# A change to a kernel

A Trainium2 kernel in Tile for eight cores. Each change is traced through the code before it is run; then its result is given, and at the end why.

## The inputs

From the reference program:

~~~python
D_MODEL = 2048
BATCH = 1
SEQ = 256
DEPTH = 2
N_A = DEPTH // 2
N_B = DEPTH - N_A
EXPAND = 2
D_INNER = EXPAND * D_MODEL
SSM_HEAD_DIM = 64
N_SSM_HEADS = D_INNER // SSM_HEAD_DIM
D_STATE = 128
N_GROUPS = 8
HEADS_PER_GROUP = N_SSM_HEADS // N_GROUPS
CONV_W = 4
CONV_DIM = D_INNER + 2 * N_GROUPS * D_STATE
IN_DIM = D_INNER + CONV_DIM + N_SSM_HEADS
CHUNK = 128
DIFF_HEAD_DIM = 64
N_DIFF_HEADS = D_MODEL // (2 * DIFF_HEAD_DIM)
Q_BLOCK = 128
NUM_BUCKETS = 32
MAX_DISTANCE = 128
D_FF = 4 * D_MODEL
NORM_EPS = 1e-6
kernel_name = "yoco_mamba2_diffattn_block"
~~~

The reference program's inputs, by name, type and shape, before any split over the cores:

~~~text
x: bfloat16 [1, 256, 2048]
a_in_proj: bfloat16 [1, 2048, 10304]
a_conv_w: bfloat16 [1, 4, 6144]
a_conv_b: bfloat16 [1, 6144]
a_dt_bias: bfloat16 [1, 64]
a_A_log: bfloat16 [1, 64]
a_D: bfloat16 [1, 64]
a_gate_norm_w: bfloat16 [1, 4096]
a_out_proj: bfloat16 [1, 4096, 2048]
kv_norm_w: bfloat16 [2048]
w_k: bfloat16 [2048, 2048]
w_v: bfloat16 [2048, 2048]
rel_bias: bfloat16 [32, 16]
b_w_q: bfloat16 [1, 2048, 2048]
b_lambda_q1: bfloat16 [1, 64]
b_lambda_k1: bfloat16 [1, 64]
b_lambda_q2: bfloat16 [1, 64]
b_lambda_k2: bfloat16 [1, 64]
b_subln_w: bfloat16 [1, 128]
b_out_proj: bfloat16 [1, 2048, 2048]
norm_pre_mix: bfloat16 [2, 2048]
norm_post_mix: bfloat16 [2, 2048]
norm_pre_mlp: bfloat16 [2, 2048]
norm_post_mlp: bfloat16 [2, 2048]
mlp_w1: bfloat16 [2, 2048, 8192]
mlp_w2: bfloat16 [2, 8192, 2048]
~~~

## The kernel

This version passes the check below. Parts that the changes do not touch are left out, as marked.

~~~python
import math
import ml_dtypes
import numpy as np
import concourse.bass as bass
import concourse.tile as tile
from concourse import mybir
BF = mybir.dt.bfloat16
F32 = mybir.dt.float32
ALU = mybir.AluOpType
ACT = mybir.ActivationFunctionType
AX = mybir.AxisListType
PSUM = bass.MemoryType.PSUM
DRAM = bass.MemoryType.DRAM
G = [list(range(8))]
EIGHT = ("core_a", "core_b", "hbm")
D = 2048
LAMBDA_INIT = 0.8 - 0.6 * math.exp(-0.3)
NEG = -1.0e30
def input_shard_spec():
    return {
        "a_dt_bias": (None, EIGHT),
        "a_A_log": (None, EIGHT),
# ... lines 23 to 33 left out
def _bucket(dist):
    n = np.maximum(dist, 0)
    nf = np.maximum(n, 1).astype(np.float32)
    large = 16 + (np.log(nf / np.float32(16)) / np.float32(math.log(8.0)) * np.float32(16)).astype(np.int32)
    return np.where(n < 16, n, np.minimum(large, 31))
# ... lines 39 to 43 left out
    after = (i[:, None] > i[None, :]).astype(np.float64)
# ... lines 45 to 54 left out
    same = (i[:, None] % 16 == i[None, :] % 16).astype(np.float32) / D
    return pack, np.concatenate([same, np.eye(128, dtype=np.float32), np.ones((128, 128), np.float32)], axis=1)
def kernel(tc, ins, outs):
    nc = tc.nc
    PE, V, S, P = nc.tensor, nc.vector, nc.scalar, nc.gpsimd
    out = outs[0]
    with (
        tc.tile_pool(name="w", bufs=26) as wp,
        tc.tile_pool(name="one", bufs=1) as one,
        tc.tile_pool(name="two", bufs=2) as two,
        tc.tile_pool(name="k1", bufs=12) as k1,
        tc.tile_pool(name="k2", bufs=8) as k2,
        tc.tile_pool(name="acc", bufs=3, space=PSUM) as acc,
        tc.tile_pool(name="zp", bufs=1, space=PSUM) as zp,
        tc.tile_pool(name="aux", bufs=4, space=PSUM) as aux,
        tc.tile_pool(name="dr", bufs=1, space=DRAM) as dr,
        tc.manual_schedule(engines={mybir.EngineType.PE, mybir.EngineType.DVE, mybir.EngineType.Activation, mybir.EngineType.Pool}),
    ):
        x_tok = [two.tile([128, D], BF, name="x_tok", tag="slots") for _ in range(2)]
        x = ins["x"][0]
        rows0 = one.tile([16, 128], BF, name="rows0")
        pk_np, fk_np = _constants()
        pk = one.tile([128, pk_np.shape[1]], BF, name="pk")
        same_t = one.tile([128, 128], F32, name="same_t")
        pk_d = nc.inline_tensor(pk_np, name="pk_c")
        ident, perm, upto, after, spread = (pk[:, 128 * n : 128 * n + 128] for n in range(5))
        hot = pk[0:33, 640:1152]
        same = same_t[:]
        rows = one.tile([128, 128], BF, name="rows")
        V.memset(rows[:], 0.0)
        def vec_rows(ap):
            return ap.rearrange("(j p) -> j p", p=128)
        def x_load(eng, c, h):
            eng.dma_start(out=x_tok[c][:, 1024 * h : 1024 * h + 1024], in_=x[128 * c : 128 * c + 128, 1024 * h : 1024 * h + 1024])
        x_load(nc.sync, 0, 0)
        half = one.tile([128, 8], F32, name="half")
        V.memset(half[:], -0.5)
        warm = one.tile([128, 8], F32, name="warm")
        S.activation(warm[:], half[:], ACT.Square)
        nc.scalar.dma_start(out=pk[:, 0:128], in_=pk_d[:, 0:128])
        nc.sync.dma_start(out=rows0[:], in_=ins["norm_pre_mix"][0].rearrange("(j p) -> j p", p=128))
        x_load(nc.scalar, 0, 1)
        x_load(nc.scalar, 1, 0)
        x_load(nc.scalar, 1, 1)
        hp = one.tile([128, 3, 8], BF, name="hp")
        pid = nc.sync.partition_id()
        gpid = nc.gpsimd.partition_id()
        cw = ins["a_conv_w"][0]
        cb = ins["a_conv_b"][0]
        for t in range(4):
            P.dma_start(out=rows[80 + 4 * t : 84 + 4 * t, :], in_=vec_rows(cw[t, bass.ds(gpid * 512, 512)]))
        P.dma_start(out=rows[96:100, :], in_=cw[:, bass.ds(gpid * 128 + 4096, 128)])
        P.dma_start(out=rows[100:104, :], in_=cw[:, bass.ds(gpid * 128 + 5120, 128)])
        win = ins["a_in_proj"][0].rearrange("(k p) n -> p k n", p=128)
        last_loads = []
        def load(dst, src, window):
            ins_ = nc.sync.dma_start(out=dst, in_=src)
            last_loads.append(ins_)
            if gate_on[0] is not None:
                tc.add_manual_dep(
                    ins_.ins,
                    gate_on[0].ins.name,
                    mybir.DependencyInfo(mybir.DependencyClass.Sync, mybir.DependencyReason.DATA),
                    reason="loads after the attention exchanges",
                )
            if len(last_loads) > window:
                tc.add_manual_dep(
                    ins_.ins,
                    last_loads[-window - 1].ins.name,
                    mybir.DependencyInfo(mybir.DependencyClass.Sync, mybir.DependencyReason.DATA),
                    reason="bounded load queue",
                )
        n_tiles = []
        gate_on = [None]
        handed = [None, None, None]
        def wt(shape, src):
            t = wp.tile([128] + shape, BF, tag="wt")
            n_tiles.append(t)
            w = 3
            if len(n_tiles) <= 15:
                load(t[:], src, 3)
            elif len(shape) == 1:
                h = shape[0] // 2
                load(t[:, 0:h], src[:, 0:h], w)
                load(t[:, h:], src[:, h:], w)
            else:
                h = shape[0] // 2
                load(t[:, 0:h, :], src[:, 0:h, :], w)
                load(t[:, h:, :], src[:, h:, :], w)
            return t
        P.dma_start(out=rows[104:108, :], in_=vec_rows(cb[bass.ds(gpid * 512, 512)]))
        P.dma_start(out=rows[108:109, :], in_=vec_rows(cb[bass.ds(gpid * 128 + 4096, 128)]))
        P.dma_start(out=rows[109:110, :], in_=vec_rows(cb[bass.ds(gpid * 128 + 5120, 128)]))
        wX = []
        for n in range(4):
            wX.append(wt([4, 512], win[:, 4 * n : 4 * n + 4, bass.ds(pid * 512 + 4096, 512)]))
            if n == 2:
                nc.sync.dma_start(out=pk[:, 128:512], in_=pk_d[:, 128:512])
                for i, k in enumerate(("a_dt_bias", "a_A_log", "a_D")):
                    nc.sync.dma_start(out=hp[:, i, :], in_=ins[k][0].partition_broadcast(128))
        wdt = one.tile([128, 16, 8], BF, name="wdt")
        load(wdt[:], win[:, :, bass.ds(pid * 8 + 10240, 8)], 3)
        wB = wt([16, 128], win[:, :, bass.ds(pid * 128 + 8192, 128)])
        wC = wt([16, 128], win[:, :, bass.ds(pid * 128 + 9216, 128)])
        wZ = [wt([4, 512], win[:, 4 * n : 4 * n + 4, bass.ds(pid * 512, 512)]) for n in range(4)]
        def late_params():
            q = P
            q.dma_start(out=rows[110:114, :], in_=vec_rows(ins["a_gate_norm_w"][0]))
            q.dma_start(out=rows[16:32, :], in_=vec_rows(ins["norm_pre_mlp"][0]))
            q.dma_start(out=rows[32:48, :], in_=vec_rows(ins["norm_pre_mlp"][1]))
            q.dma_start(out=rows[48:64, :], in_=vec_rows(ins["norm_pre_mix"][1]))
            q.dma_start(out=rows[64:80, :], in_=vec_rows(ins["kv_norm_w"]))
            q.dma_start(out=rows[114:115, :], in_=vec_rows(ins["b_subln_w"][0]))
            q.dma_start(out=pk[:, 512:640], in_=pk_d[:, 512:640])
            q.dma_start(out=pk[0:33, 640:1152], in_=pk_d[0:33, 640:1152])
            q.dma_start(out=same_t[:], in_=nc.inline_tensor(fk_np, name="fk_c")[:, 0:128])
            for n, (k, l) in enumerate((("norm_post_mix", 0), ("norm_post_mlp", 0), ("norm_post_mix", 1), ("norm_post_mlp", 1))):
                q.dma_start(out=post8[:, n, :], in_=ins[k][l].rearrange("(q f) -> q f", q=8))
            for c in range(2):
                q.dma_start(
                    out=x_own[:, c, :],
                    in_=x[bass.ds(gpid * 16 + 128 * c, 16), :].rearrange("i (q f) -> q i f", q=8),
                )
            q.dma_start(out=relb[0:32, :], in_=ins["rel_bias"][:, :])
            for n, k in enumerate(("b_lambda_q1", "b_lambda_k1", "b_lambda_q2", "b_lambda_k2")):
                q.dma_start(out=lam_in[:, n, :], in_=ins[k][0].partition_broadcast(128))
        post8 = one.tile([8, 4, 256], BF, name="post8")
        lam_in = one.tile([128, 4, 64], BF, name="lam_in")
        relb = one.tile([33, 2], BF, name="relb")
        V.memset(relb[:], 1.0)
        h_own = [one.tile([128, 256], F32, name=f"h_own{c}") for c in range(2)]
        x_own = one.tile([128, 2, 256], BF, name="x_own")
        def col_tiles(ap, rows_, cols, total):
            v = ap.rearrange("(k p) n -> p k n", p=128)
            nk = v.shape[1]
            return {
                (h, n): wt([rows_, cols], v[:, rows_ * h : rows_ * h + rows_, cols * n : cols * n + cols])
                for n in range(total // cols)
                for h in range(nk // rows_)
            }
        tO = col_tiles(ins["a_out_proj"][0], 4, 512, D)
        def wO(k, n):
            return tO[k // 4, n][:, k % 4, :]
        def w1_tiles(l, t, js, hs=(0, 1)):
            v = ins["mlp_w1"][l].rearrange("(k p) n -> p k n", p=128)
            for j in js:
                for h in hs:
                    t[h, j] = wt([8, 256], v[:, 8 * h : 8 * h + 8, 256 * j : 256 * j + 256])
            return lambda kb, n: t[kb // 8, n // 2][:, kb % 8, 128 * (n % 2) : 128 * (n % 2) + 128]
        def w2_tiles(l, t, ns):
            v = ins["mlp_w2"][l].rearrange("(k p) n -> p k n", p=128)
            for n in ns:
                for h in range(2):
                    t[h, n] = wt([4, 512], v[:, 4 * h : 4 * h + 4, 512 * n : 512 * n + 512])
            return lambda k, n: t[k // 4, n][:, k % 4, :]
        w1a, w2a = w1_tiles(0, {}, range(4)), w2_tiles(0, {}, range(4))
        def proj_weights(ap):
            v = ap.rearrange("(k p) n -> p k n", p=128)
            return [wt([8, 256], v[:, 8 * n : 8 * n + 8, :]) for n in range(2)]
        wv = proj_weights(ins["w_v"])
        wk = proj_weights(ins["w_k"])
        wq = proj_weights(ins["b_w_q"][0])
        tO2 = col_tiles(ins["b_out_proj"][0], 2, 1024, D)
        def wo2(k, n):
            return tO2[0, n // 2][:, k, 512 * (n % 2) : 512 * (n % 2) + 512]
        t1b, t2b = {}, {}
        w1_tiles(1, t1b, range(2))
        ones_f = one.tile([128, 128], F32, name="ones_f")
        V.memset(ones_f[:], 1.0)
        pcol = one.tile([128, 128], F32, name="pcol")
        raw = one.tile([128, 6, 259], BF, name="raw")
        V.memset(raw[:, :, 0:3], 0.0)
        def rsqrt(dst, src):
            P.tensor_tensor(dst, src, half[:, 0 : src.shape[1]], ALU.pow)
        def b8(ap, n):
            return ap.unsqueeze(2).broadcast_to([128, 8, n])
        pc_ps = aux.tile([128, 128], BF, tag="aux")
        PE.transpose(pc_ps[:, 0:16], rows0[:], ident[0:16, 0:16])
        V.tensor_copy(pcol[:, 0:16], pc_ps[:, 0:16])
        ident_f = one.tile([128, 128], F32, name="ident_f")
        xsq = two.tile([128, D], BF, name="xsq", tag="send")
        ss_x = one.tile([128, 2], F32, name="ss_x")
        hpf = one.tile([128, 3, 8], F32, name="hpf")
        negA = one.tile([128, 8], F32, name="negA")
        uTh = [two.tile([128, 8, 256], BF, name="uT", tag="every", bufs=4) for _ in range(2)]
        def uT(kb, tok=slice(0, 256)):
            return uTh[kb // 8][:, kb % 8, tok]
        for c in range(2):
            for g in range(4):
                ps = (aux if g % 2 else acc).tile([128, 4, 128], BF, tag="aux" if g % 2 else "acc")
                for j in range(4):
                    kb = 4 * g + j
                    PE.transpose(ps[:, j, :], x_tok[c][:, 128 * kb : 128 * kb + 128], ident)
                if g == 3 or (g == 1 and c == 1):
                    for j in range(4):
                        kb = 4 * g + j
                        S.mul(uT(kb, slice(128 * c, 128 * c + 128)), ps[:, j, :], pcol[:, kb : kb + 1])
                else:
                    V.tensor_tensor(
                        uTh[g // 2][:, 4 * (g % 2) : 4 * (g % 2) + 4, 128 * c : 128 * c + 128],
                        ps[:],
                        pcol[:, 4 * g : 4 * g + 4].unsqueeze(2).broadcast_to([128, 4, 128]),
                        ALU.mult,
                    )
        for c in range(2):
            S.activation(xsq[:], x_tok[c][:], ACT.Square, accum_out=ss_x[:, c : c + 1])
        V.tensor_copy(ident_f[:], ident)
        xps = [(zp if n == 3 else acc).tile([128, 512], F32, name="xps", tag="z" if n == 3 else "acc") for n in range(4)]
        def x_block(n):
            for c in range(2):
                for kb in range(4 * n, 4 * n + 4):
                    for ct in range(4):
                        PE.matmul(
                            xps[ct][:, 128 * c : 128 * c + 128],
                            lhsT=wX[n][:, kb % 4, 128 * ct : 128 * ct + 128],
                            rhs=uT(kb, slice(128 * c, 128 * c + 128)),
                            start=kb == 0 and c == 0,
                            stop=kb == 15 and c == 1,
                        )
        x_block(0)
        x_block(1)
        pc2 = aux.tile([128, 46], BF, tag="aux")
        PE.transpose(pc2[:], rows[64:110, :], ident[64:110, 64:110])
        V.tensor_scalar(ss_x[:], ss_x[:], 1.0 / D, 1e-6, ALU.mult, ALU.add)
        rs_x = one.tile([128, 2], F32, name="rs_x")
        rsqrt(rs_x[:], ss_x[:])
        V.tensor_copy(pcol[:, 80:110], pc2[:, 16:46])
        cdiag = one.tile([128, 24, 128], BF, name="cdiag")
        def make_cdiag(eng, lo, hi):
            eng.tensor_tensor(
                cdiag[:, lo:hi, :],
                ident.unsqueeze(1).broadcast_to([128, hi - lo, 128]),
                pcol[:, 80 + lo : 80 + hi].unsqueeze(2).broadcast_to([128, hi - lo, 128]),
                ALU.mult,
            )
        make_cdiag(V, 0, 8)
        make_cdiag(P, 8, 16)
        make_cdiag(P, 16, 24)
        dgs = []
        for c in range(2):
            dg = k1.tile([128, 128], F32, name="dg", tag="k1")
            V.tensor_scalar(dg[:], ident_f[:], rs_x[:, c : c + 1], None, ALU.mult)
            dgs.append(dg)
        V.tensor_copy(hpf[:], hp[:])
        S.activation(negA[:], hpf[:, 1, :], ACT.Exp)
        V.tensor_scalar(negA[:], negA[:], -1.0, None, ALU.mult)
        x_block(2)
        rs_ps = aux.tile([128, 256], F32, tag="aux")
        for c in range(2):
            PE.matmul(rs_ps[:, 128 * c : 128 * c + 128], lhsT=ones_f[:], rhs=dgs[c][:], start=True, stop=True)
        rs_bc = one.tile([128, 256], F32, name="rs_bc")
        V.tensor_copy(rs_bc[:], rs_ps[:])
        x_block(3)
        xbc = one.tile([128, 6, 256], BF, name="xbc")
        def tap_col(ct, t):
            return 4 * t + ct if ct < 4 else 4 * ct + t
        def conv_raw(ct, ps):
            V.tensor_tensor(raw[:, ct, 3:259], ps[:, 0:256], rs_bc[:], ALU.mult)
        def conv_pe(ct):
            cv = aux.tile([128, 256], F32, tag="aux")
            for t in range(4):
                PE.matmul(cv[:], lhsT=cdiag[:, tap_col(ct, t), :], rhs=raw[:, ct, t : t + 256], start=t == 0, stop=t == 3)
            S.activation(xbc[:, ct, :], cv[:], ACT.Silu, bias=pcol[:, 104 + ct : 105 + ct])
        for ct in range(4):
            conv_raw(ct, xps[ct])
        dt_ps = aux.tile([128, 2, 8], F32, tag="aux")
# ... lines 321 to 323 left out
        dtv = one.tile([128, 2, 8], F32, name="dtv")
        dta = one.tile([128, 2, 8], F32, name="dta")
# ... lines 326 to 331 left out
        av = one.tile([128, 2, 8], F32, name="av")
        ah = one.tile([128, 2, 8], BF, name="ah")
        al = one.tile([128, 2, 8], BF, name="al")
# ... lines 335 to 338 left out
        R = [None] * 4
        def make_R(c, eng):
            for n, a in enumerate((ah, al)):
                r = k2.tile([128, 8, 128], BF, name="R", tag="k2")
                eng.tensor_tensor(r[:], upto.unsqueeze(1).broadcast_to([128, 8, 128]), b8(a[:, c, :], 128), ALU.mult)
                R[2 * c + n] = r
        def decay(c):
            sm = aux.tile([128, 2, 8], F32, tag="aux")
# ... lines 347 to 349 left out
            ecum = two.tile([128, 2, 8], F32, name="ecum")
            E = k2.tile([128, 8, 128], BF, name="E", tag="k2")
            for hf in range(2):
                ps = aux.tile([128, 4, 128], F32, tag="aux")
# ... lines 354 to 358 left out
        def bc_proj(ct, w):
            ps = aux.tile([128, 256], F32, tag="aux")
            for kb in range(16):
                PE.matmul(ps[:], lhsT=w[:, kb, :], rhs=uT(kb), start=kb == 0, stop=kb == 15)
            conv_raw(ct, ps)
        dec = [None, None]
        MT = [None, None]
        cbms = [None, None]
        def cb_mask(c):
            tok = slice(128 * c, 128 * c + 128)
            cbp = aux.tile([128, 128], F32, tag="aux")
            PE.matmul(cbp[:], lhsT=xbc[:, 4, tok], rhs=xbc[:, 5, tok], start=True, stop=True)
            cbm = k1.tile([128, 128], BF, name="cbm", tag="k1")
            V.tensor_tensor(cbm[:], cbp[:], upto, ALU.mult)
            cbms[c] = cbm
        def mask_decay(c, eng):
            mt = k2.tile([128, 8, 128], BF, name="MT", tag="k2")
            eng.tensor_tensor(mt[:], dec[c][1][:], cbms[c][:].unsqueeze(1).broadcast_to([128, 8, 128]), ALU.mult)
            MT[c] = mt
        zps = [None, None]
        def z_block(c, kbs):
            for kb in kbs:
                if kb == 0:
                    zps[c] = (acc, zp)[c].tile([128, 512], F32, name="zps", tag=("acc", "z")[c])
                PE.matmul(
                    zps[c][:],
                    lhsT=uT(kb, slice(128 * c, 128 * c + 128)),
                    rhs=wZ[kb // 4][:, kb % 4, :],
                    start=kb == 0,
                    stop=kb == 15,
                )
        state = one.tile([128, 512], BF, name="state")
        ys = [None, None]
        xds = [None, None]
        def ssd_x(c):
            tok = slice(128 * c, 128 * c + 128)
            xt = aux.tile([128, 8, 64], BF, tag="aux")
            for ct in range(4):
                PE.transpose(xt[:, 2 * ct : 2 * ct + 2, :].rearrange("p a b -> p (a b)"), xbc[:, ct, tok], ident)
            xd = k1.tile([128, 8, 64], BF, name="xd", tag="k1")
            V.tensor_tensor(xd[:], xt[:], b8(dtv[:, c, :], 64), ALU.mult)
            xD = k1.tile([128, 8, 64], BF, name="xD", tag="k1")
            V.tensor_tensor(xD[:], xt[:], b8(hpf[:, 2, :], 64), ALU.mult)
            xds[c] = (xd, xD)
        def ssd_y(c):
            xd, xD = xds[c]
            y = acc.tile([128, 8, 64], F32, name="y", tag="acc")
            for r in range(8):
                PE.matmul(y[:, r, :], lhsT=MT[c][:, r, :], rhs=xd[:, r, :], start=r == 0, stop=False)
            PE.matmul(y[:], lhsT=ident, rhs=xD[:], start=False, stop=True)
            ys[c] = y
            if c == 0:
                ys[c] = k2.tile([128, 8, 64], F32, name="yy", tag="k2")
                S.copy(ys[c][:], y[:])
        bts = k1.tile([128, 128], BF, name="bts", tag="k1")
        xw = k1.tile([128, 8, 64], BF, name="xw", tag="k1")
        def state_in():
            bt = aux.tile([128, 128], BF, tag="aux")
            PE.transpose(bt[:], xbc[:, 4, 0:128], ident)
            S.copy(bts[:], bt[:])
            P.tensor_tensor(xw[:], xds[0][0][:], b8(dec[0][0][:, 1, :], 64), ALU.mult)
        def state_mm():
            st = aux.tile([128, 512], F32, tag="aux")
            PE.matmul(st[:], lhsT=bts[:], rhs=xw[:], start=True, stop=True)
            S.copy(state[:], st[:])
        def y_inter():
            yi = aux.tile([128, 8, 64], F32, tag="aux")
            PE.matmul(yi[:], lhsT=xbc[:, 5, 128:256], rhs=state[:], start=True, stop=True)
            yy = k2.tile([128, 8, 64], F32, name="yy", tag="k2")
            V.tensor_tensor(yy[:], yi[:], b8(dec[1][0][:, 0, :], 64), ALU.mult)
            V.tensor_tensor(yy[:], yy[:], ys[1][:], ALU.add)
            ys[1] = yy
        ggs = [None, None]
        def gate(c):
            sz = k2.tile([128, 512], F32, name="sz", tag="k2")
            gg = k1.tile([128, 512], BF, name="gg", tag="k1")
            S.activation(sz[:], zps[c][:], ACT.Silu, scale=rs_x[:, c : c + 1])
            V.tensor_tensor(gg[:], sz[:], ys[c][:].rearrange("p a b -> p (a b)"), ALU.mult)
            ggs[c] = gg
        def param_cols():
            pc3 = aux.tile([128, 128], BF, tag="aux")
            PE.transpose(pc3[:], rows[:], ident)
            V.tensor_copy(pcol[:, 16:80], pc3[:, 16:80])
            V.tensor_copy(pcol[:, 110:114], pc3[:, 110:114])
            V.tensor_scalar(pcol[:, 114:115], pc3[:, 114:115], 1.0 - LAMBDA_INIT, None, ALU.mult)
# ... lines 444 to 473 left out
        wpost = one.tile([128, 4, 256], BF, name="wpost")
        class Exchange:
            def __init__(self, n, pieces=0, split=False):
                self.outs = [two.tile([128, 8, 256], BF, name="every", tag="every", bufs=4)[:] for _ in range(n)]
# ... lines 478 to 482 left out
                if pieces:
                    self.slots = two.tile([128, 8, 256], BF, name="slots", tag="slots")
                    w = 128 // pieces
                    self.outs += [self.slots[w * k : w * k + w, :, :] for k in range(pieces)]
                self.block = tc.collective(
                    replica_groups=G,
                    shared_outs=whole + ([self.slots[:]] if pieces else []),
                    sems=len(self.outs),
                )
                self.cc = self.block.__enter__()
                self.inc = []
            def broadcast(self, src, **how):
                i = len(self.inc)
                self.inc.append(self.cc.remote_dma_broadcast_einops(self.outs[i], src, remote_sem=self.cc.sems[i], **how))
            def gather(self, mine):
                self.broadcast(mine, repeat="R p f -> S p R f")
            def scatter(self, send):
                k, w = len(self.inc) - self.n, D // self.pieces
                self.broadcast(
                    send[:, w * k : w * k + w],
                    rearrange="R (S i) (q f) -> S (q i) R f",
                    sizes=dict(q=8 // self.pieces),
                )
            def wait(self, i):
                self.cc.wait_inc(self.cc.sems[i], self.inc[i], acquire=[self.outs[i]])
                if i == len(self.outs) - 1:
                    self.block.__exit__(None, None, None)
                return self.outs[i]
            def received(self):
                for k in range(self.pieces):
                    self.wait(self.n + k)
                return self.slots
        shared = [None]
        def transposed_psum(src):
            ps = aux.tile([128, 2, 128], BF, tag="aux")
            for b in range(2):
                PE.transpose(ps[:, b, :], src[:, 128 * b : 128 * b + 128], ident)
            return ps
        def weighted(ps, wcol):
            mine = k1.tile([128, 256], BF, name="mine", tag="k1")
            handed[0] = V.tensor_tensor(
                mine[:].rearrange("p (b q i) -> p b q i", b=2, q=8),
                ps[:].rearrange("p b (q i) -> p b q i", q=8),
                pcol[:, wcol : wcol + 16].rearrange("p (q b) -> p b q", b=2).unsqueeze(3).broadcast_to([128, 2, 8, 16]),
                ALU.mult,
            )
            return mine
        epsv = [one.tile([128, 1], F32, name=f"epsv{c}") for c in range(2)]
        hms = [one.tile([128, 1], F32, name=f"hms{c}") for c in range(2)]
        every = [None, None]
        def exchange(c, slots, n, pe_sum, then):
            yield
            ss = two.tile([128, 4], F32, name="ss")
            sq = k1.tile([128, 256], BF, name="sq", tag="k1")
            mw = k1.tile([128, 256], F32, name="mw", tag="k1")
            if pe_sum:
                ms_ = []
                for h in range(2):
                    m = aux.tile([128, 128], F32, name="msum", tag="aux")
                    for r in range(8):
                        handed[1] = PE.matmul(
                            m[:], lhsT=ident, rhs=slots[:, r, 128 * h : 128 * h + 128], start=r == 0, stop=r == 7
                        )
                    ms_.append(m)
                for h in range(2):
                    S.activation(sq[:, 0:128], ms_[h][:], ACT.Square, accum_out=ss[:, 3 * h : 3 * h + 1])
                    V.tensor_tensor(mw[:, 128 * h : 128 * h + 128], ms_[h][:], wpost[:, n, 128 * h : 128 * h + 128], ALU.mult)
            else:
                m = k1.tile([128, 256], F32, name="m", tag="k1")
                V.tensor_reduce(m[:], slots[:].rearrange("p r f -> p f r"), AX.X, ALU.add)
                S.activation(sq[:], m[:], ACT.Square, accum_out=ss[:, 0:1])
                V.tensor_tensor(mw[:], m[:], wpost[:, n, :], ALU.mult)
            if then == "attn":
# ... lines 556 to 560 left out
            yield
            ag = Exchange(2, 2 if c == 1 else 0) if then == "attn" else Exchange(1, 0, then == "final")
            ncol = 3 if then == "attn" else 1
            ps = aux.tile([128, 3], F32, tag="aux")
            PE.matmul(ps[:, 0:ncol], lhsT=same, rhs=ss[:, 0:ncol], start=True, stop=not pe_sum)
            if pe_sum:
                PE.matmul(ps[:, 0:1], lhsT=same, rhs=ss[:, 3:4], start=False, stop=True)
            ms = two.tile([128, 1], F32, name="ms")
            V.tensor_scalar(ms[:], ps[:, 0:1], epsv[c][:] if n in (1, 3) else 1e-6, None, ALU.add)
            r = two.tile([128, 1], F32, name="rr", bufs=4)
            rsqrt(r[:], ms[:])
            hb = k1.tile([128, 256], BF, name="hb", tag="k1")
            if then == "attn":
# ... lines 574 to 577 left out
                ms2 = two.tile([128, 1], F32, name="ms2")
                V.tensor_scalar(ms2[:], hms[c][:], 0.0, 1e-6, ALU.max, ALU.add)
                r2 = two.tile([128, 1], F32, name="r2")
# ... lines 581 to 593 left out
                if c == 1:
                    shared[0] = ag
                else:
                    ag.wait(1)
                yield
# ... lines 599 to 602 left out
            if then == "final":
                for k in range(2):
                    ag.broadcast(hb[64 * k : 64 * k + 64, :], repeat="R (q i) f -> S (R i) (q f)", sizes=dict(q=4))
                for k in range(2):
                    w = slice(1024 * k, 1024 * k + 1024)
                    nc.sync.dma_start(out=out[0, 128 * c : 128 * c + 128, w], in_=ag.wait(k))
                yield
                return
            yield
            ps = transposed_psum(hb)
            ag.gather(weighted(ps, 16 if then == "mlp0" else 32)[:])
            every[c] = ag.wait(0)
            if then == "mlp1":
# ... lines 616 to 621 left out
            ps = aux.tile([128, 3], F32, tag="aux")
# ... lines 623 to 627 left out
        def square_mw(mw, ss):
            sq = k1.tile([128, 256], BF, name="sq", tag="k1")
            S.activation(sq[:], mw[:], ACT.Square, accum_out=ss[:, 2:3])
        def more_stats(c, mw, ss):
            hm = k1.tile([128, 256], BF, name="hm", tag="k1")
            V.tensor_tensor_reduce(hm[:], h_own[c][:], mw[:], 2.0, 0.0, ALU.mult, ALU.add, accum_out=ss[:, 1:2])
        def pre_hms(c, ps, col, ms):
            t = two.tile([128, 2], F32, name="hst")
            V.reciprocal(t[:, 1:2], ms[:])
            V.scalar_tensor_tensor(hms[c][:], ps[:, col + 1 : col + 2], t[:, 1:2], hms[c][:], ALU.mult, ALU.add)
            V.tensor_copy(t[:, 0:1], ps[:, col : col + 1])
            return t
        def new_hms(c, t, r):
            V.scalar_tensor_tensor(hms[c][:], t[:, 0:1], r[:], hms[c][:], ALU.mult, ALU.add)
        def ublk(ev, kb):
            b, q = kb % 2, kb // 2
            o = 16 * (8 * b + q)
            return ev[:, :, o : o + 16]
        sends = [None, None]
        def project_out(c, lhs, rhs, scale=None, pieces=1):
            send = two.tile([128, D], BF, name="send", tag="send")
            nk = len(lhs)
            blocks = ((0, 0, 512, S), (1, 0, 512, S if nk == 8 else V), (2, 0, 512, S), (3, 0, 256, S), (3, 256, 512, V))
            for n, lo, hi, eng in blocks:
                ps = acc.tile([128, 512], F32, tag="acc")
                for k in range(nk):
                    PE.matmul(ps[:, lo:hi], lhsT=lhs[k], rhs=rhs(k, n)[:, lo:hi], start=k == 0, stop=k == nk - 1)
                    if k % 2 == 1 and k != nk - 1 and (n < 3 or k % 4 == 3):
                        yield
                dst = send[:, 512 * n + lo : 512 * n + hi]
                if eng is V:
                    last = V.tensor_scalar(dst, ps[:, lo:hi], 1.0 if scale is None else scale, None, ALU.mult)
                else:
                    S.activation(dst, ps[:, lo:hi], ACT.Copy, scale=1.0 if scale is None else scale)
                if n == 1 and pieces == 2:
                    if shared[0] is None:
# ... lines 664 to 676 left out
        def ssd_gT(c):
            gg = ggs[c]
            gT = k1.tile([128, 4, 128], BF, name="gT", tag="k1")
            for h in range(2):
                gt = acc.tile([128, 2, 128], BF, tag="acc")
                for k in range(2):
                    PE.transpose(gt[:, k, :], gg[:, 256 * h + 128 * k : 256 * h + 128 * k + 128], ident)
                V.tensor_tensor(
                    gT[:, 2 * h : 2 * h + 2, :],
                    gt[:],
                    pcol[:, 110 + 2 * h : 112 + 2 * h].unsqueeze(2).broadcast_to([128, 2, 128]),
                    ALU.mult,
                )
            junk = k1.tile([128, 512], BF, name="junk", tag="k1")
            ss = two.tile([128, 1], F32, name="gss")
            S.activation(junk[:], gg[:], ACT.Square, accum_out=ss[:])
            V.tensor_scalar(ss[:], ss[:], 1.0 / 512, 1e-5, ALU.mult, ALU.add)
            rg = two.tile([128, 1], F32, name="rg")
            rsqrt(rg[:], ss[:])
            gTs[c] = (gT, rg)
        def ssd_out(c):
            gT, rg = gTs[c]
            return project_out(c, [gT[:, k, :] for k in range(4)], wO, rg[:])
        hTs = [None, None]
        def mlp_up(c, w1):
            hT = k2.tile([128, 8, 128], BF, name="hT", tag="k2")
            hTs[c] = hT
            ev = every[c]
            for hf in range(2):
                ps = acc.tile([128, 4, 128], F32, tag="acc")
                for j in range(4):
                    n = 4 * hf + j
                    for kb in range(16):
                        PE.matmul(
                            ps[:, j, :].rearrange("p (a b) -> p a b", a=8),
                            lhsT=w1(kb, n),
                            rhs=ublk(ev, kb),
                            start=kb == 0,
                            stop=kb == 15,
                        )
                        if kb == 7:
                            yield
                    if j < 3:
                        yield
                rl = k1.tile([128, 4, 128], BF, name="rl", tag="k1")
                S.activation(rl[:], ps[:], ACT.Relu)
                V.tensor_tensor(hT[:, 4 * hf : 4 * hf + 4, :], rl[:], rl[:], ALU.mult)
                yield
        def mlp_down(c, w2, pieces=1):
            hT = hTs[c]
            return project_out(c, [hT[:, n, :] for n in range(8)], w2, None, pieces)
        bias_m = one.tile([128, 2, 256], BF, name="bias_m")
        nlam = one.tile([128, 1], F32, name="nlam")
        def post_weights(ns):
            for n in ns:
                ps = aux.tile([128, 256], F32, tag="aux")
                PE.matmul(ps[:], lhsT=spread[0:8, :], rhs=post8[:, n, :], start=True, stop=True)
                S.copy(wpost[:, n, :], ps[:])
        def own_rows():
            st = two.tile([128, 2], F32, name="xst")
            for c in range(2):
                P.tensor_copy(h_own[c][:], x_own[:, c, :])
                sq = k1.tile([128, 256], BF, name="sq", tag="k1")
                S.activation(sq[:], x_own[:, c, :], ACT.Square, accum_out=st[:, c : c + 1])
            return st
        def own_stats(st):
            ps = aux.tile([128, 2], F32, tag="aux")
            PE.matmul(ps[:], lhsT=same, rhs=st[:], start=True, stop=True)
            for c in range(2):
                S.copy(hms[c][:], ps[:, c : c + 1])
        tvs = []
        tbs = []
        def attention_setup():
            for hd in range(2):
                ps = aux.tile([128, 512], F32, tag="aux")
                PE.matmul(ps[:], lhsT=relb[:, hd : hd + 1].broadcast_to([33, 128]), rhs=hot, start=True, stop=True)
                tb = k1.tile([128, 512], BF, name="tb", tag="k1")
                S.copy(tb[:], ps[:])
                tbs.append(tb)
        def attention_setup1():
            for hd in range(2):
                tv = dr.tile([128, 512], BF, name=f"tv{hd}")
                P.dma_start(out=tv[:], in_=tbs[hd][:])
                tvs.append(tv)
        def attention_setup2():
            for hd in range(2):
                t0 = tvs[hd][:]
                P.dma_start(out=bias_m[:, hd, :], in_=bass.AP(t0.tensor, t0.offset + 127, [[511, 128], [1, 256]]))
            lf = one.tile([128, 4, 64], F32, name="lf")
            P.tensor_copy(lf[:], lam_in[:])
            lj = one.tile([128, 64], F32, name="lj")
            ls = one.tile([128, 2], F32, name="ls")
            for n in range(2):
                V.tensor_tensor_reduce(lj[:], lf[:, 2 * n, :], lf[:, 2 * n + 1, :], 1.0, 0.0, ALU.mult, ALU.add, accum_out=ls[:, n : n + 1])
            S.activation(ls[:], ls[:], ACT.Exp)
            V.scalar_tensor_tensor(nlam[:], ls[:, 1:2], -LAMBDA_INIT, ls[:, 0:1], ALU.add, ALU.subtract)
        kT = one.tile([128, 2, 256], BF, name="kT")
        vt = one.tile([128, 2, 256], BF, name="vt")
        qTs = [None, None]
        def attn_proj(c):
            kv, u = every[c]
            tok = slice(128 * c, 128 * c + 128)
            qT = k1.tile([128, 2, 128], BF, name="qT", tag="k1")
            vT = k1.tile([128, 2, 128], BF, name="vT", tag="k1")
            qTs[c] = qT
            for dst, ws, ev, sc in ((kT[:, :, tok], wk, kv, 1.0), (qT[:], wq, u, 0.125), (vT[:], wv, kv, 1.0)):
                ps = acc.tile([128, 2, 128], F32, tag="acc")
                for hd in range(2):
                    for kb in range(16):
                        PE.matmul(
                            ps[:, hd, :].rearrange("p (a b) -> p a b", a=8),
                            lhsT=ws[kb // 8][:, kb % 8, 128 * hd : 128 * hd + 128],
                            rhs=ublk(ev, kb),
                            start=kb == 0,
                            stop=kb == 15,
                        )
                        if kb == 7:
                            yield
                    if hd == 0:
                        yield
                S.activation(dst, ps[:], ACT.Copy, scale=sc)
                yield
            vp = aux.tile([128, 2, 128], BF, tag="aux")
            for hd in range(2):
                PE.transpose(vp[:, hd, :], vT[:, hd, :], ident)
            S.copy(vt[:, c, :], vp[:].rearrange("p a b -> p (a b)"))
            yield
        def attn_core(c):
            qT = qTs[c]
            nk = 128 * (c + 1)
            E = k2.tile([128, 4, 256], BF, name="aE", tag="k2")
            mx = two.tile([128, 4], F32, name="mx")
            sm = two.tile([128, 4], F32, name="asm")
            rc = two.tile([128, 4], F32, name="arc")
            lgs = []
            for cc_ in range(2):
                lg = aux.tile([128, 2, 256], F32, name="lg", tag="aux")
                PE.matmul(lg[:, :, 0:nk], lhsT=ident, rhs=bias_m[:, :, 256 - nk : 256], start=True, stop=False)
                lgs.append(lg)
            yield
            for hd in range(2):
                for cc_ in range(2):
                    pr = slice(64 * cc_, 64 * cc_ + 64)
                    PE.matmul(lgs[cc_][:, hd, 0:nk], lhsT=qT[pr, hd, :], rhs=kT[pr, hd, 0:nk], start=False, stop=hd == 1)
            yield
            def top(cc_):
                V.tensor_reduce(mx[:, 2 * cc_ : 2 * cc_ + 2], lgs[cc_][:, :, 0:nk], AX.X, ALU.max, negate=True)
            def exps(n):
                hd, cc_ = n // 2, n % 2
                m = 2 * cc_ + hd
                S.activation(E[:, n, 0:nk], lgs[cc_][:, hd, 0:nk], ACT.Exp, bias=mx[:, m : m + 1], accum_out=sm[:, n : n + 1])
            top(0)
            if c == 0:
                top(1)
                for n in range(4):
                    exps(n)
            else:
                exps(0)
                exps(2)
# ... lines 836 to 841 left out
            def scales(hd):
                V.reciprocal(rc[:, 2 * hd : 2 * hd + 2], sm[:, 2 * hd : 2 * hd + 2])
                yield
                V.tensor_scalar(rc[:, 2 * hd + 1 : 2 * hd + 2], rc[:, 2 * hd + 1 : 2 * hd + 2], nlam[:], None, ALU.mult)
                a1 = k1.tile([128, 256], BF, name="a1", tag="k1")
                if c == 0 and hd == 0:
                    V.tensor_scalar(a1[:, 0:nk], E[:, 2 * hd, 0:nk], rc[:, 2 * hd : 2 * hd + 1], None, ALU.mult)
                else:
                    S.activation(a1[:, 0:nk], E[:, 2 * hd, 0:nk], ACT.Copy, scale=rc[:, 2 * hd : 2 * hd + 1])
                a1s.append(a1)
                yield
            def joined(hd):
                a1 = a1s[hd]
                V.scalar_tensor_tensor(a1[:, 0:nk], E[:, 2 * hd + 1, 0:nk], rc[:, 2 * hd + 1 : 2 * hd + 2], a1[:, 0:nk], ALU.mult, ALU.add)
# ... lines 856 to 865 left out
            o = acc.tile([128, 2, 128], F32, name="o", tag="acc")
            oj = k1.tile([128, 128], BF, name="oj", tag="k1")
            os_ = two.tile([128, 2], F32, name="os_")
            ro = two.tile([128, 2], F32, name="ro")
            on = k1.tile([128, 2, 128], BF, name="on", tag="k1")
            aTs = []
            for hd in range(2):
                tp = aux.tile([128, 2, 128], BF, tag="aux")
                for kc in range(c + 1):
                    PE.transpose(tp[:, kc, :], a1s[hd][:, 128 * kc : 128 * kc + 128], ident)
                aT = k1.tile([128, 2, 128], BF, name="aT", tag="k1")
                S.copy(aT[:, 0 : c + 1, :], tp[:, 0 : c + 1, :])
                aTs.append(aT)
                yield
            for hd in range(2):
                for kc in range(c + 1):
                    PE.matmul(o[:, hd, :], lhsT=aTs[hd][:, kc, :], rhs=vt[:, kc, 128 * hd : 128 * hd + 128], start=kc == 0, stop=kc == c)
            for hd in range(2):
                S.activation(oj[:], o[:, hd, :], ACT.Square, accum_out=os_[:, hd : hd + 1])
            V.tensor_scalar(os_[:], os_[:], 1.0 / 128, 1e-5, ALU.mult, ALU.add)
            rsqrt(ro[:], os_[:])
            oc = k1.tile([128, 2, 128], BF, name="oc", tag="k1")
# ... lines 888 to 892 left out
            tp = aux.tile([128, 2, 128], BF, tag="aux")
            for hd in range(2):
                PE.transpose(tp[:, hd, :], on[:, hd, :], ident)
            oT = k1.tile([128, 2, 128], BF, name="oT", tag="k1")
            S.mul(oT[:], tp[:], pcol[:, 114:115])
# ... lines 898 to 900 left out
        def attn_out(c):
            return project_out(c, [oTs[c][:, hd, :] for hd in range(2)], wo2, None, 2 if c == 0 else 1)
        def weave(main, side=None, plan=(), rest=True):
            plan = list(plan)
            u = 0
            for _ in main:
                u += 1
                while side is not None and plan and plan[0] <= u:
                    plan.pop(0)
                    next(side, None)
            if side is not None and rest:
                for _ in side:
                    pass
        def weave2(main, *sides):
            sides = [(g, list(p)) for g, p in sides]
            u = 0
            for _ in main:
                u += 1
                for g, p in sides:
                    while p and p[0] <= u:
                        p.pop(0)
                        next(g, None)
            for g, _ in sides:
                for _ in g:
                    pass
        def chain(*gens):
            for g in gens:
                yield from g()
        def keep_busy(n, cols=512):
            ps = aux.tile([128, cols], F32, name="busy", tag="aux")
            for _ in range(n):
                PE.matmul(ps[:], lhsT=ident, rhs=raw[:, 4:6, 0:256] if cols == 512 else ident, start=True, stop=True)
        def run(g):
            for _ in g:
                pass
        ssd_gT(0)
        z_block(1, range(4, 8))
        run(ssd_out(0))
        x1 = exchange(0, sends[0], 0, True, "mlp0")
        st = own_rows()
        post_weights((0,))
        ssd_y(1)
        y_inter()
        z_block(1, range(8, 16))
        gate(1)
        next(x1)
        next(x1)
        post_weights((1, 2, 3))
        ssd_gT(1)
        next(x1)
        attention_setup()
        weave(ssd_out(1), x1, (2,), rest=False)
        own_stats(st)
        def mlp0_setup():
            for n in range(16):
                if n == 0:
                    run(x1)
                if n == 4:
                    attention_setup1()
                if n == 15:
                    attention_setup2()
                yield
        def both(main, side):
            for _ in main:
                next(side, None)
                yield
        def steps(g, n):
            for _ in range(n):
                next(g, None)
        MLP_PLAN = (1, 7, 15, 18, 22)
        MLP_PLAN_A = (1, 7, 7, 13, 13, 13, 13, 14, 18, 18, 18)
        weave(
            both(chain(lambda: mlp_up(0, w1a), lambda: mlp_down(0, w2a)), mlp0_setup()),
            exchange(1, sends[1], 0, False, "mlp0"),
            MLP_PLAN,
        )
        weave(
            chain(lambda: mlp_up(1, w1a), lambda: mlp_down(1, w2a)),
            exchange(0, sends[0], 1, False, "attn"),
            MLP_PLAN_A,
        )
        x2 = exchange(1, sends[1], 1, True, "attn")
        gate_on[0] = handed[2]
        w1_tiles(1, t1b, range(2, 3))
        w1_tiles(1, t1b, range(3, 4), (0,))
        p0 = attn_proj(0)
        steps(p0, 8)
        c0 = attn_core(0)
        steps(c0, 3)
        steps(c0, 2)
        steps(c0, 1)
        steps(c0, 1)
        steps(x2, 2)
        steps(c0, 1)
        steps(x2, 1)
        steps(p0, 4)
        steps(c0, 2)
        steps(x2, 1)
        steps(p0, 1)
        steps(c0, 1)
        steps(x2, 2)
        steps(c0, 1)
        keep_busy(6)
        steps(x2, 2)
        steps(c0, 1)
        steps(x2, 2)
        run(c0)
        run(x2)
        p1 = attn_proj(1)
        run(attn_out(0))
        gate_on[0] = handed[2]
        w1b = w1_tiles(1, t1b, range(3, 4), (1,))
        w2_tiles(1, t2b, range(1))
        x3 = exchange(0, sends[0], 2, True, "mlp1")
        steps(p1, 5)
        steps(x3, 2)
        steps(p1, 2)
        steps(x3, 1)
        steps(p1, 1)
        steps(x3, 1)
        c1 = attn_core(1)
        steps(c1, 2)
        steps(x3, 1)
        gate_on[0] = handed[0]
        w2b = w2_tiles(1, t2b, range(1, 4))
        steps(c1, 1)
        steps(p1, 4)
        steps(c1, 1)
        steps(c1, 6)
        run(p1)
        steps(x3, 1)
        def late1():
            yield from c1
            yield from attn_out(1)
        def late2():
            yield from exchange(1, sends[1], 2, False, "mlp1")
        weave2(
            chain(lambda: mlp_up(0, w1b), lambda: mlp_down(0, w2b)),
            (late1(), (3, 4, 6, 9, 9, 10, 11, 12, 13, 14)),
            (x3, (6,)),
            (late2(), (16, 16, 24, 25, 27, 28, 31)),
        )
        weave(
            chain(lambda: mlp_up(1, w1b), lambda: mlp_down(1, w2b, 2)),
            exchange(0, sends[0], 3, False, "final"),
            MLP_PLAN,
        )
        weave(exchange(1, sends[1], 3, True, "final"))
~~~

## The check

Each version is built for the chip and then run in the instruction-level simulator with its race detector on. The run must end, and the outputs must be finite and agree with the reference within bounds. A version can fail by a data race, a semaphore race, a deadlock, NaN or inf, wrong values, a read of memory that it has not written, or a refusal by the build. The simulator fills memory that was never written with NaN and refuses most reads of bytes that still belong to an earlier tile. Tile gives a tile its slot at its first write; tiles of one tag take their slots in the order in which the code first writes them, while other ready work may be reordered; a deadlock over slots is found when the kernel is built.

## Change 1, to the kernel above

~~~diff
--- before.py
+++ after.py
@@ -92,10 +92,8 @@
         warm = one.tile([128, 8], F32, name="warm")
         S.activation(warm[:], half[:], ACT.Square)
         nc.scalar.dma_start(out=pk[:, 0:128], in_=pk_d[:, 0:128])
-        nc.sync.dma_start(out=rows0[:], in_=ins["norm_pre_mix"][0].rearrange("(j p) -> j p", p=128))
+        nc.scalar.dma_start(out=rows0[:], in_=ins["norm_pre_mix"][0].rearrange("(j p) -> j p", p=128))
         x_load(nc.scalar, 0, 1)
-        x_load(nc.scalar, 1, 0)
-        x_load(nc.scalar, 1, 1)
         hp = one.tile([128, 3, 8], BF, name="hp")
         pid = nc.sync.partition_id()
         gpid = nc.gpsimd.partition_id()
@@ -148,6 +146,9 @@
         wX = []
         for n in range(4):
             wX.append(wt([4, 512], win[:, 4 * n : 4 * n + 4, bass.ds(pid * 512 + 4096, 512)]))
+            if n == 0:
+                x_load(nc.sync, 1, 0)
+                x_load(nc.sync, 1, 1)
             if n == 2:
                 nc.sync.dma_start(out=pk[:, 128:512], in_=pk_d[:, 128:512])
                 for i, k in enumerate(("a_dt_bias", "a_A_log", "a_D")):
@@ -239,9 +240,9 @@
         uTh = [two.tile([128, 8, 256], BF, name="uT", tag="every", bufs=4) for _ in range(2)]
         def uT(kb, tok=slice(0, 256)):
             return uTh[kb // 8][:, kb % 8, tok]
-        for c in range(2):
+        def x_transposed(c):
             for g in range(4):
-                ps = (aux if g % 2 else acc).tile([128, 4, 128], BF, tag="aux" if g % 2 else "acc")
+                ps = (aux if g % 2 or c else acc).tile([128, 4, 128], BF, tag="aux" if g % 2 or c else "acc")
                 for j in range(4):
                     kb = 4 * g + j
                     PE.transpose(ps[:, j, :], x_tok[c][:, 128 * kb : 128 * kb + 128], ident)
@@ -256,12 +257,9 @@
                         pcol[:, 4 * g : 4 * g + 4].unsqueeze(2).broadcast_to([128, 4, 128]),
                         ALU.mult,
                     )
-        for c in range(2):
-            S.activation(xsq[:], x_tok[c][:], ACT.Square, accum_out=ss_x[:, c : c + 1])
-        V.tensor_copy(ident_f[:], ident)
         xps = [(zp if n == 3 else acc).tile([128, 512], F32, name="xps", tag="z" if n == 3 else "acc") for n in range(4)]
-        def x_block(n):
-            for c in range(2):
+        def x_block(n, cs=(0, 1)):
+            for c in cs:
                 for kb in range(4 * n, 4 * n + 4):
                     for ct in range(4):
                         PE.matmul(
@@ -271,7 +269,13 @@
                             start=kb == 0 and c == 0,
                             stop=kb == 15 and c == 1,
                         )
-        x_block(0)
+        x_transposed(0)
+        x_block(0, (0,))
+        x_transposed(1)
+        x_block(0, (1,))
+        for c in range(2):
+            S.activation(xsq[:], x_tok[c][:], ACT.Square, accum_out=ss_x[:, c : c + 1])
+        V.tensor_copy(ident_f[:], ident)
         x_block(1)
         pc2 = aux.tile([128, 46], BF, tag="aux")
         PE.transpose(pc2[:], rows[64:110, :], ident[64:110, 64:110])
@@ -799,7 +803,7 @@
             vp = aux.tile([128, 2, 128], BF, tag="aux")
             for hd in range(2):
                 PE.transpose(vp[:, hd, :], vT[:, hd, :], ident)
-            S.copy(vt[:, c, :], vp[:].rearrange("p a b -> p (a b)"))
+            (V.tensor_copy if c == 0 else S.copy)(vt[:, c, :], vp[:].rearrange("p a b -> p (a b)"))
             yield
         def attn_core(c):
             qT = qTs[c]
@@ -945,9 +949,9 @@
         gate(1)
         next(x1)
         next(x1)
+        next(x1)
         post_weights((1, 2, 3))
         ssd_gT(1)
-        next(x1)
         attention_setup()
         weave(ssd_out(1), x1, (2,), rest=False)
         own_stats(st)
@@ -1014,13 +1018,14 @@
         x3 = exchange(0, sends[0], 2, True, "mlp1")
         steps(p1, 5)
         steps(x3, 2)
+        steps(p1, 1)
+        steps(x3, 1)
         steps(p1, 2)
         steps(x3, 1)
-        steps(p1, 1)
+        c1 = attn_core(1)
+        steps(c1, 1)
         steps(x3, 1)
-        c1 = attn_core(1)
-        steps(c1, 2)
-        steps(x3, 1)
+        steps(c1, 1)
         gate_on[0] = handed[0]
         w2b = w2_tiles(1, t2b, range(1, 4))
         steps(c1, 1)
@@ -1036,7 +1041,7 @@
             yield from exchange(1, sends[1], 2, False, "mlp1")
         weave2(
             chain(lambda: mlp_up(0, w1b), lambda: mlp_down(0, w2b)),
-            (late1(), (3, 4, 6, 9, 9, 10, 11, 12, 13, 14)),
+            (late1(), (3, 4, 6, 9, 11, 12, 13, 14, 15, 15)),
             (x3, (6,)),
             (late2(), (16, 16, 24, 25, 27, 28, 31)),
         )
~~~

### Trace

1. Hunks in order.
 - rows0 load moves from `nc.sync` to `nc.scalar`. The two x_tok[1] halves move from `nc.scalar` to `nc.sync`, behind the first wX load.
 - The transpose loop becomes `x_transposed(c)`. For c = 1 all four `ps` tiles take tag "aux" instead of alternating acc and aux.
 - `x_block(n, cs)` is split for n = 0, with x_transposed(1) between the halves. The xsq/ss_x squares and the ident_f copy move after it.
 - The vt copy for c = 0 goes from ScalarE to VectorE (PSUM bf16 to SBUF bf16).
 - The third `next(x1)` runs before post_weights((1,2,3)) and ssd_gT(1).
 - The p1, x3 and c1 steps before `gate_on[0] = handed[0]` are regrouped.
 - late1's plan changes from (3,4,6,9,9,10,11,12,13,14) to (3,4,6,9,11,12,13,14,15,15).

2. Loads. x_tok[1] is first written by `x_load(nc.sync, 1, 0)`, which is traced before x_transposed(1), its first reader. Tag "slots" still sees x_tok[0] first and x_tok[1] second. Both x_loads bypass `load()`, so `last_loads` and its window of 3 are unchanged: the fourth gated load still waits on the first. Does an x load wait on something that waits on it? Its destination is a fresh slot with no earlier holder, so there is no slot wait to close a cycle. rows0 is read by `PE.transpose(pc_ps[:, 0:16], rows0[:], ...)`, traced later; the wait for the DMA's completion is generated from that dependency, whichever queue issues it. The Trainium skill's DMA page says that placing DMAs on one queue does not order their completion; nothing here relies on queue order, since each reader depends on its own load.

3. Slots of acc. The xps tiles are created before x_transposed(0), but take slots at first write, in x_block(0,(0,)). First writes: c=0 g=0 (acc slot 1), g=1 (aux), g=2 (acc slot 2), g=3 (aux); then xps[0], xps[1], xps[2] in acc and xps[3] in z. xps[0] takes slot 3. xps[1] and xps[2] need g0 and g2 released; their readers are the `V.tensor_tensor` multiplies, traced before x_block. Now acc and z are fully held by xps until conv_raw. Could x_transposed(1) then need acc? With c = 1, `g % 2 or c` is truthy for every g, so its tiles all go to aux. Had acc remained there, that would have been a slot cycle; the tag expression excludes it.

4. Slots of aux. Four slots. Earlier tenants are pc_ps (read by the V copy), g1 and g3 of c = 0, each read directly after its transposes. Then c = 1 g0..g3 take four tiles, each read in its own iteration: g0, g2 by V, g1 and g3 by `S.mul`. pc2 and rs_ps follow. No aux tile's last reader lies behind a later aux first write in program order. The banks are 3 + 1 + 4 = 8, as before. A tile of [128,4,128] bf16 is 1024 bytes, inside a 2 KiB bank.

5. Accumulation bits. In xps[ct], the first matmul is kb=0, c=0, start=True: it clears the whole bank's bits and writes columns 0..127. kb 1..3 of c=0 accumulate. Then x_block(0,(1,)) starts at kb=0, c=1 with start=False: columns 128..255 still have clear bits, so it overwrites, and kb 1..3 add. Does a transpose in between disturb these bits? The Trainium skill's PSUM page says a 2-byte transpose clears its bank's bits as `first_mm` does, but the c=1 transposes target aux banks, not the xps banks. The last matmul is kb=15, c=1 in x_block(3), stop=True. Every pair (kb, c) is visited once: block 0 as two calls, blocks 1 to 3 with default cs=(0,1). Sound.

6. Reads in x_block(0,(0,)). rhs is `uT(kb, 0:128)` for kb 0..3, written by V at g=0, c=0. For c=1, kb 0..3 come from V at g=0, c=1. wX[0] is loaded. All are traced before.

7. Moved squares. ss_x is first read by `V.tensor_scalar(ss_x...)` after x_block(1); the squares now sit right before x_block(1). ident_f is first read in the dgs loop, later still. ident (pk columns 0..127) is long loaded. xsq stays one tile written twice on ScalarE, and no reader exists. Order on ScalarE: S.mul for c=0 g=3, c=1 g=1 and g=3, then squares; none waits on a later item.

8. vt copy on VectorE. The operands are one PSUM bf16 input [128,256] and an SBUF bf16 output, which is legal. vp is written by two transposes that follow the ScalarE write of vT. V's next items in program order wait on that chain, but the chain has only earlier-traced work in it. The aux tile is released by V now. The reader of vt[:, 0, :] is the `o` matmul in c0, and the last `steps(p0, 1)` precedes the later c0 steps; the positions of these steps are unchanged.

9. Third `next(x1)`. x1 is exchange(0, ..., 0, True, "mlp0"). Step 2 uses wpost[:, 0], made by post_weights((0,)). Step 3 opens the Exchange, makes ps, ms, rr and hb; with n = 0 the printed code uses 1e-6, not epsv. Does it need wpost 1..3? The printed reads use index n only. Some of its body is left out; it ran before own_stats in both versions, so hms has the same state, and own_rows comes earlier in both. ps is consumed within the step, so no aux tile is held across post_weights. hb (k1, 12 slots) is now written before gT and junk; it lives until the fourth step inside ssd_out(1). Live k1 tiles then include hb, mw, gT and the two tbs, with short-lived sq and junk: well below 12. The fourth step of x1 stays at unit 2 of ssd_out(1).

10. p1/x3/c1 regrouping. Before: p1 5, x3 2, p1 2, x3 1, p1 1, x3 1, c1 2, x3 1. After: p1 5, x3 2, p1 1, x3 1, p1 2, x3 1, c1 1, x3 1, c1 1. Totals are p1 8, x3 5, c1 2 both times. c1's first step reads qTs[1], set in p1's first step. Its second step reads qT and kT[:, :, 0:256]: attn_proj yields four times per destination, so kT finishes at step 4 and qT at step 8, both before.
 Aux: c1 step 1 now takes two lg banks before x3's fifth step; formerly both c1 steps ran before it. The lg count held is two in both cases, leaving two for x3. The lg group stays open across that step, but x3 writes different banks, so bits survive. x3's step 5 lies partly in left-out lines, and nothing printed there touches lg.
 handed[0], used as the gate, is set by `weighted`; x3's fifth step comes before the assignment in both versions.

11. late1. Both plans have ten entries. late2 evaluates `sends[1]` on its first next at u = 16; the tenth late1 step now falls at u = 15, still ahead. mlp_up yields eight times per half, so hf = 1's acc tile is first written on the way to u = 9, and its Relu runs before u = 16. All moved entries (9 to 15) lie inside that half: the rl of half 0 precedes them and the rl of half 1 follows them, as before. Hence the first-write order in acc, k1, k2 and send is unchanged; only matmuls inside one half move. At most mlp_up's bank plus late1's o or block tiles is held: attn_out has nk = 2, so the inner yield never fires and no block is left half-done there. project_out's tail is not shown and its step count is unaltered.

12. Weighing. No fault was followed to a failure. The riskiest new access is the set of c=1 transposes between the two halves of x_block(0) while acc is fully held; `(aux if g % 2 or c else acc)` closes it. The remaining doubt rests on left-out exchange lines and slot effects there. A pass is forecast.

Verdict before the run: it passes the check (chance of passing: 89 in 100).

### Result

The version passed the check.

## Why change 1 passed

A near version deadlocked:

~~~text
concourse.bass_interp.DeadlockException: Deadlock detected!
Tile ps_339 (needed by I-340, InstMatmult from kernel.py::248) is waiting for a slot of tag 'acc' of pool 'acc' (bufs=3); all of that tag's slots are held by xps_292, xps_293, xps_294.
Tile t_229 (needed by I-230, InstDMACopy from kernel.py::109) is waiting for a slot of tag 'wt' of pool 'w' (bufs=26); all of that tag's slots are held by t_151, t_155, t_157, t_163, t_167, t_169, t_171, t_173, t_175, t_177, t_186, t_188, t_190, t_192, t_194, t_196, t_199, t_202, t_205, t_208, t_211, t_214, t_217, t_220, t_223, t_226.
[cut]
~~~

From that version to this one:

~~~diff
--- before.py
+++ after.py
@@ -243,5 +243,5 @@
         def x_transposed(c):
             for g in range(4):
-                ps = (aux if g % 2 else acc).tile([128, 4, 128], BF, tag="aux" if g % 2 else "acc")
+                ps = (aux if g % 2 or c else acc).tile([128, 4, 128], BF, tag="aux" if g % 2 or c else "acc")
                 for j in range(4):
                     kb = 4 * g + j
~~~

The riskiest place is x_transposed(1), now run while `x_block(0, (0,))` has already given xps[0], xps[1] and xps[2] all three acc slots; xps[3] has the one z slot. Those tiles stay live until `conv_raw`, which needs their c = 1 columns, which need uT for c = 1, which needs these transposes. `(aux if g % 2 or c else acc)` sends all four c = 1 tiles to aux, where each is read in its own iteration, so slots free without xps.

The near version differs only in that expression. There g = 0 of c = 1 asks for acc, and the message says so: ps_339, needed by a matmul, waits for tag acc, whose slots are held by xps_292, xps_293, xps_294. The wt wait in the same message is likely downstream: weight tiles whose readers never issue.

The earlier kernel could alternate acc and aux because both transposes were traced before `x_block(0)`. The deciding rule is the one stated under The check, and the message agrees with it: a slot is taken at first write. The xps slots come back only after their last reader. The split sums stay correct because c = 1 begins with start false on columns whose bits the first matmul cleared (PSUM skill page).

The trace in hindsight. The forecast was right, and step 3 decided it: it found acc and z full of xps and named the tag expression that avoids the slot cycle, which the near version's message confirms. Two sentences of the trace are too broad, without effect on the verdict. Step 8 calls the `o` matmul in c0 the reader of `vt[:, 0, :]`, but the `o` matmul in c1 reads it too, at kc = 0; it is traced later still. Step 4's claim that no aux tile's last reader lies behind a later aux first write holds for the tiles it lists, not for the whole kernel: the two lg tiles of attn_core are both written before either is read. Recounts hold: 3 + 1 + 4 banks, eight mlp_up yields per half, p1 8, x3 5 and c1 2 steps, ten late1 entries. Step 9 rests partly on left-out exchange lines (where hb is written, who else reads ps), and its "well below 12" was not totalled; steps 10 and 11 lean on unseen parts of exchange, attn_core and project_out. The pass settles those doubts for the build and the simulator; nothing was run on a chip.

To carry over. When a phase that allocates from a PSUM tag is moved between the first and last writes of long-lived accumulators, check that its tiles use a tag those accumulators do not fill, if the accumulators need its output to finish.
